# A change to a kernel

A Trainium2 kernel in raw Bass. Each change is traced through the code before it is run; then its result is given, and at the end why.

## The inputs

From the reference program:

~~~python
D_MODEL = 1024
BATCH = 1
SEQ = 256
DEPTH = 1
GRID_W = 64
CTX_LEN = 256
EPS = 1e-6
GROUP_DIM = 64
CONV_GROUPS = 4
CONV_W = CONV_GROUPS * GROUP_DIM
CONV_K = 3
SGU_GROUPS = 4
SGU_W = SGU_GROUPS * GROUP_DIM
CHUNK = 128
NA_HEADS = 8
NA_HEAD_DIM = GROUP_DIM
NA_W = NA_HEADS * NA_HEAD_DIM
NA_KH = 8
NA_KW = 16
MIX_W = CONV_W + SGU_W + NA_W
IN_W = 3 * CONV_W + 2 * SGU_W + 3 * NA_W
PEER_HEADS = 8
PEER_NKEYS = 128
PEER_N = PEER_NKEYS * PEER_NKEYS
PEER_DKEY = 256
PEER_TOPK = 16
TOKEN_BLOCK = 128
kernel_name = "hybrid_conv_sgu_natten_peer_dit"
_drawn_inputs = setup_inputs
def setup_inputs(seed: int = 0) -> dict:
    key = jax.random.key(seed)
    ks = jax.random.split(key, 21)
    D = D_MODEL
    def nrm(k, shape, s):
        return jax.random.normal(k, shape, jnp.float32) * s
    return {
        "x": nrm(ks[0], (BATCH, SEQ, D), 1.0),
        "c": nrm(ks[1], (BATCH, D), 1.0),
        "ctx": nrm(ks[2], (BATCH, CTX_LEN, D), 1.0),
        "c_ctx": nrm(ks[3], (D,), 1.0),
        "ada_w": nrm(ks[4], (DEPTH, D, 6 * D), 0.5 * D ** -0.5),
        "ada_b": nrm(ks[5], (DEPTH, 6 * D), 0.02),
        "norm1_g": 1.0 + nrm(ks[6], (DEPTH, D), 0.05),
        "w_in": nrm(ks[7], (DEPTH, D, IN_W), D ** -0.5),
        "conv_w": nrm(ks[8], (DEPTH, CONV_K, CONV_W), CONV_K ** -0.5),
        "sgu_w": nrm(ks[9], (DEPTH, SGU_GROUPS, CHUNK, CHUNK), CHUNK ** -0.5),
        "sgu_b": 1.0 + nrm(ks[10], (DEPTH, SGU_GROUPS, CHUNK), 0.1),
        "sgu_norm_g": 1.0 + nrm(ks[11], (DEPTH, SGU_W), 0.05),
        "na_rpb": nrm(ks[12], (DEPTH, NA_HEADS, 2 * NA_KH - 1, 2 * NA_KW - 1), 0.2),
        "out_norm_g": 1.0 + nrm(ks[13], (DEPTH, MIX_W), 0.05),
        "w_out": nrm(ks[14], (DEPTH, MIX_W, D), MIX_W ** -0.5),
        "norm2_g": 1.0 + nrm(ks[15], (DEPTH, D), 0.05),
        "peer_wq": nrm(ks[16], (DEPTH, D, PEER_HEADS * PEER_DKEY), D ** -0.5),
        "peer_subkeys": nrm(ks[17], (DEPTH, PEER_HEADS, 2, PEER_NKEYS, PEER_DKEY // 2), (PEER_DKEY // 2) ** -0.5),
        "peer_u": nrm(ks[18], (DEPTH, PEER_N, D), D ** -0.5),
        "peer_v": nrm(ks[19], (DEPTH, PEER_N, D), 0.5),
        "final_norm_g": 1.0 + nrm(ks[20], (D,), 0.05),
    }
def setup_inputs(seed=0):
    import zlib
    import numpy as np
    out = dict(_drawn_inputs(seed))
    spreads = {}
    factors = {'sgu_b': 4.66, 'sgu_norm_g': 6.662, 'na_rpb': 4.662, 'out_norm_g': 2.932, 'norm2_g': 2.743}
    for name, (base, spread) in spreads.items():
        noise = np.random.default_rng([zlib.crc32(name.encode()), seed]).standard_normal(out[name].shape)
        drawn = base * np.exp(spread * noise) if base else spread * noise
        out[name] = __import__('jax').numpy.asarray(drawn.astype(out[name].dtype))
    for name, factor in factors.items():
        out[name] = (out[name] * factor).astype(out[name].dtype)
    return out
~~~

## The kernel

This version passes the check below. Parts that the changes do not touch are left out, as marked.

~~~python
from contextlib import ExitStack
import concourse.bass as bass
from concourse import mybir
F32 = mybir.dt.float32
F32R = mybir.dt.float32r
U32 = mybir.dt.uint32
ALU = mybir.AluOpType
ACT = mybir.ActivationFunctionType
AX = mybir.AxisListType
P = 128
D = 1024
KD = D // P
T = 256
TB = T // P
CTX = 256
KEYS = T + CTX
HEADS, HD = 8, 64
# ... lines 18 to 20 left out
PH = 8
NK = 128
TOPK = 16
LISTS = 2 * PH
BLK = 256
RING = 4
SIDE = 2
NEG = -1.0e30
LOWEST = -3.0e38
# ... lines 30 to 40 left out
MERGE = CHUNKS - GROUPS
A_AT = 8192
SCRATCH = (24576 - A_AT) // ND
EXP_AT = 56
TURN_AT = 72
EARLY = 32
GATHER = 4
WIDE_GATHER = 8
LATE = GROUPS - 1
OUT_BANKS = ((4, 3), (5, 3), (6, 2))
assert A_AT + CHUNKS * ND <= 28672 and EXP_AT < TURN_AT < MERGE
COL_C = 0
COL_ADA_B = COL_C + 2 * KD
COL_N1 = COL_ADA_B + 6 * KD
COL_N2 = COL_N1 + KD
COL_OG = COL_N2 + KD
COL_CONV = COL_OG + KD
COLS = COL_CONV + 3 * CONV_T
# ... lines 59 to 64 stand in the diff
    splits = []
    def ada(b):
        steps.append(("ada", b))
        behind.append(b)
    def turn():
        if behind:
            b = behind.pop(0)
            steps.append(("spread" if b // 4 == G2 else "column", b))
    for i in range(4):
        ada(4 * SC1 + i)
        if i == 0:
            steps.append(("stat1", 0))
        if i == 1:
            steps.append(("in_part", 0))
        ada(4 * SH1 + i)
        turn()
        turn()
        if i == 0:
            steps += [("split", n) for n in range(len(OWN))]
# ... lines 84 to 86 left out
    steps += [("split", len(OWN)), ("in_part", 3)]
    later = [4 * s + b for s in (G1, SH2, SC2) for b in range(4)]
    for b in (4, 3, 1, 2, 0, 5, 6, 7, 8, 9, 10):
        steps.append(("w_in", b))
        splits.append(("w_in", b))
        if b == 3:
            steps.append(("ctx_squares", 0))
        if b == 4:
            steps.append(("split", len(OWN) + 1))
        elif b != 3 and len(splits) + 1 < W_IN_BLOCKS:
# ... lines 97 to 103 left out
        if b in (7, 8):
            ada(later.pop(0))
        if b not in (3, 4, 10):
            ada(later.pop(0))
# ... lines 108 to 114 left out
    pairs = HEADS * TB // 2
    for j in range(pairs + 2):
        if j < pairs:
            steps += [("score_pair", j), ("scores", 2 * j), ("scores", 2 * j + 1)]
        if j < 2:
            ada(later.pop(0))
# ... lines 121 to 143 left out
    ada(4 * G2)
    ada(4 * G2 + 1)
    splits += [("w_q", b) for b in range(PH)]
    for b in range(PH):
        steps.append(("w_q", b))
# ... lines 149 to 155 left out
        elif b >= 3 and b < 6:
            steps.append(("split", q0 + b + 2))
        if b >= 2:
            steps.append(("keys", b - 1))
        if b == 3:
            steps += [("rows_turned", n) for n in range(2)]
        if b in (4, 5):
            ada(4 * G2 + b - 2)
    turn()
    steps.append(("keys", PH - 1))
    return steps, splits
def blocks_of(steps):
    out = []
    for kind, b in steps:
        if kind == "w_out":
            out += [("w_out", n) for n in range(4)]
        elif kind in ("ada", "w_in", "w_q"):
            out.append((kind, b))
# ... lines 174 to 181 stand in the diff
    first_side = early.index(side[0]) - RING + 0.5
    asked = {}
    for n, b in enumerate(early):
        mine = [m for m in early[:n] if m not in OWN and (m in side) == (b in side)]
        depth = SIDE if b in side else RING
        if b in OWN or len(mine) < depth:
            asked[b] = first_side if b in side else -1
        else:
# ... lines 190 to 200 stand in the diff
def row_pace(n):
    before_gates = DOTS - LATE
    if n < EARLY:
        return 10 + 6 * n // 5
    if n < before_gates:
        return row_pace(EARLY - 1) + (3 * (n - EARLY) + 3) // 2
    if n < before_gates + WIDE_GATHER:
        return row_pace(before_gates - 1) + n - before_gates + 1
    return None
def row_fill(n):
    return sum(row_slot(m) == row_slot(n) for m in range(n + 1))
def bank_uses(steps):
    place, used, turn = {}, [0] * 8, [0]
    def put(name, b):
        place[name] = (b, used[b])
        used[b] += 1
    def ring(name, banks=(0, 1, 2, 3)):
        put(name, banks[turn[0] % len(banks)])
        turn[0] += 1
    sections = {SC1: 4, SH1: 5, G1: 6, SH2: 7, SC2: 6}
    for kind, n in steps:
        if kind == "stat1":
            put((kind, n), 7)
        elif kind == "w_in" and n >= 7:
# ... lines 225 to 228 left out
        elif kind == "in_part":
            if n == 0:
                for m, (matrix, b) in enumerate(OWN):
                    put((matrix, b, 0), 6 + m)
        elif (kind, n) in OWN:
            pass
        elif kind == "w_in":
# ... lines 236 to 244 left out
        elif kind == "score_pair":
            for e in range(2):
                put(("scores", 2 * n + e), (4, 2)[n % 2] + e)
# ... lines 248 to 266 left out
        elif kind in ("squares", "split", "weight_rest", "context", "ctx_squares", "yn", "yn_round", "yn_rest", "quarter", "scores", "scaled_h", "x_squares"):
# ... lines 268 to 270 left out
        elif kind == "ada" and n in (4 * G2, 4 * G2 + 1):
            put((kind, n), 4 + n % 2)
        elif kind == "ada" and n in LAST_TWO:
            put((kind, n), n % 2)
        else:
            if (kind, n) == ("w_q", 0):
                turn[0] = 0
            ring((kind, n))
    return place, used
def build(nc, x_t, ctx_t, cols, rows, sgu_gain, final_gain, constants, sgu_wt, bias_mask, ada_w, w_in,
          w_out, w_q, subkeys_t, peer_u_t, peer_u, peer_v, out):
    steps, splits = schedule()
    blocks, rings = blocks_of(steps)
    place, used = bank_uses(steps)
    ring_of = {block: n for ring in rings for n, block in enumerate(ring)}
    sources = {"ada": ada_w, "w_in": w_in, "w_out": w_out, "w_q": w_q}
    v_rows = peer_v.rearrange("(a b) d -> a b d", b=NK)
    q0 = splits.index(("w_q", 0))
    def whole(n):
        return sum(kind != "w_out" for kind, _ in splits[:n + 1])
    def last_read(block_name):
        kind, b = block_name
        if kind == "w_in":
            return ("w_in", b, 1 if b >= 7 else 0)
        return ("w_out", 3) if kind == "w_out" else block_name
    with ExitStack() as stack:
        def sbuf(name, shape, dtype=F32):
            return stack.enter_context(nc.sbuf_tensor(name, shape, dtype))
        def sem(name):
            return stack.enter_context(nc.semaphore(name))
        bank = [stack.enter_context(nc.psum_tensor(f"bank{b}", [P, 512], F32)) for b in range(8)]
        with ExitStack() as views:
            def view(name, size, dtype=F32R):
                return views.enter_context(nc.sbuf_tensor(name, [P, size], dtype))
            view("below_h", 2048)
            h_low = view("h_low", KD * KEYS)
            view("above_h", 13312 - 6144)
            query_hi0 = view("query_hi0", KD * BLK)
            view("below_ring2", 1024)
            ring2_low = view("ring2_low", RING * KD * BLK)
            ring_low = view("ring_low", RING * KD * BLK)
        with ExitStack() as views:
            view("below_own", 8192)
            own_low = view("own_low", len(OWN) * KD * BLK)
        with ExitStack() as views:
            view("below_yn", 2048)
            yn_low = view("yn_low", KD * T)
            out_hi2 = view("out_hi2", KD * BLK)
        A = sbuf("A", [P, 32768])
        A3 = A[:, A_AT:A_AT + CHUNKS * ND].rearrange("p (c t) -> p c t", t=ND)
        at = [0]
        def part(size, start=None):
            if start is not None:
                at[0] = start
            at[0] += size
            return A[:, at[0] - size:at[0]]
# ... lines 327 to 332 left out
        cv_at = at[0]
# ... lines 334 to 336 left out
        SV = part(TB * BLK).rearrange("p (b c) -> p b c", b=TB)
# ... lines 338 to 343 left out
        sg_gain = part(BLK)
        assert at[0] <= 24576
# ... lines 346 to 349 left out
        WR = part(RING * KD * BLK, 24576).rearrange("p (s k n) -> p s k n", s=RING, k=KD)
        own = A[:, 8192:8192 + len(OWN) * KD * BLK].rearrange("p (s k n) -> p s k n", s=len(OWN), k=KD)
        own_lo = own_low[:, :].rearrange("p (s k n) -> p s k n", s=len(OWN), k=KD)
        WR_lo = ring_low[:, :].rearrange("p (s k n) -> p s k n", s=RING, k=KD)
        WR2_lo = ring2_low[:, :].rearrange("p (s k n) -> p s k n", s=RING, k=KD)
        WR2 = A[:, 16384:24576].rearrange("p (s k n) -> p s k n", s=RING, k=KD)
# ... lines 356 to 365 left out
        all_i = A[:, 27648:28160].rearrange("p (n l k) -> p n l k", l=2, k=TOPK)
        all_v = A[:, 28160:28416].rearrange("p (n k) -> p n k", k=TOPK)
        all_p = A[:, 28416:28672].bitcast(U32).rearrange("p (n k) -> p n k", k=TOPK)
        digit = A[:, 26880:27136].bitcast(U32).rearrange("p (l n) -> p l n", l=2)
        expert = A[:, 27136:27264].bitcast(U32)
        h2_rows = A[:, 0:SUBS * D].rearrange("p (s d) -> p s d", s=SUBS)
        turned_tokens = A[:, 15360:16384]
        with ExitStack() as views:
            query_hi2 = view("query_hi2", KD * BLK)
            query_hi3 = view("query_hi3", KD * BLK)
        bias = sbuf("stage", [P, 4, D])
        with ExitStack() as views:
            stage2 = view("stage2", 4 * D, F32)
        BM = bias[:, :, :].rearrange("p s d -> p (s d)").rearrange("p (h b n) -> p h b n", h=HEADS, b=TB)
        side_raw = bias[:, :, :].rearrange("p s d -> p (s d)").rearrange("p (s k n) -> p s k n", s=SIDE, k=KD)
        hi = sbuf("hi", [P, 2, D], F32R)
        lo = sbuf("lo", [P, 2, D], F32R)
        with ExitStack() as views:
            sums = []
# ... lines 385 to 390 stand in the diff
            out_hi3 = view("out_hi3", KD * BLK)
        x1n = sbuf("x1n", [P, TB, D])
        OT = A[:, A_AT:A_AT + KD * ND].rearrange("p (m t) -> p m t", t=ND)
        YN_lo = yn_low[:, :].rearrange("p (k t) -> p k t", k=KD)
        yn_hi = h2_hi
        tile_hi = [t[:, :, :].rearrange("p a b -> p (a b)").rearrange("p (k n) -> p k n", k=KD)
                   for t in (hi, lo)]
        place_hi = [t[:, :].rearrange("p (k n) -> p k n", k=KD) for t in (query_hi0, yn_low, query_hi2, query_hi3)]
        weight_hi = [tile_hi[0], out_hi3[:, :].rearrange("p (k n) -> p k n", k=KD)]
        weight_hi += [tile_hi[(n + 1) % 2] for n in range(2, 13)]
        weight_hi += [t[:, :].rearrange("p (k n) -> p k n", k=KD) for t in (out_hi2, out_hi3)]
        weight_hi += [place_hi[n] for n in (0, 2, 3, 1, 0, 1, 0, 1)]
        hi_free = [None, None, None, splits[0]] + splits[2:W_IN_BLOCKS] + [("w_in", 10), ("w_in", 10)]
# ... lines 404 to 409 stand in the diff
        g2b = sbuf("g2b", [P, D])
        gate_buf = sbuf("gate_buf", [P, 4, GT, NK])
        ONE1 = gate_buf[:, 0:2]
        ONE2 = gate_buf[:, 2:4]
        mrow = gate_buf[:, 0, :, :].rearrange("p (n a) b -> p n (a b)", n=2)
        rinv = gate_buf[:, 2, :, :].rearrange("p a b -> p (a b)")
        root = gate_buf[:, 3, :, :].rearrange("p a b -> p (a b)")
        roots = [root, gate_buf[:, 1, :, :].rearrange("p a b -> p (a b)")]
        fin = gate_buf[:, :, :, :].rearrange("p a b c -> p (a b c)")[:, 0:D]
        choice = sbuf("choice", [P, 3, TB, P])
        choice_t = sbuf("choice_t", [P, 3, ND])
        gelu_buf = choice[:, 0:2, :, :].rearrange("p n b t -> p n (b t)")[:, :, 0:ND]
        row_expert = sbuf("row_expert", [P, SUBS, ROWS], U32)
        row_gate = sbuf("row_gate", [P, SUBS, ROWS])
        row_dot = sbuf("row_dot", [P, SUBS, ROWS])
        con = sbuf("con", [P, 5 * P + 2 + SUB])
        ident, ones, group_ones, iota, row_ones = (con[:, n * P:(n + 1) * P] for n in range(5))
        row_pick = con[:, 5 * P:5 * P + 2]
        fold4 = con[:, 5 * P + 2:5 * P + 2 + SUB]
        colv = sbuf("colv", [P, COLS])
        csil = sbuf("csil", [P, KD, 32])
        exp_first = sbuf("exp_first", [P, 1])
        mod = sbuf("mod", [P, 5, KD, 2])
        gain1 = sbuf("gain1", [P, KD, 2])
        gain2 = sbuf("gain2", [P, KD])
        eps = sbuf("eps", [P, 1])
        gms = sbuf("gms", [P, 3, TB * SGU_G])
        nmax = sbuf("nmax", [P, HEADS * TB])
        psum_ = sbuf("psum_", [P, HEADS * TB])
        pinv = sbuf("pinv", [P, HEADS * TB])
        top_v = sbuf("top_v", [P, TB, 2, TOPK])
        top_i = sbuf("top_i", [P, TB, 2, TOPK], U32)
        gsum = sbuf("gsum", [P, 2, TB * PH])
        fsum = sbuf("fsum", [P, 3, TB * 2])
# ... lines 444 to 449 stand in the diff
        bank_free = [sem(f"bank_free{b}") for b in range(8)]
        dve_done = sem("dve_done")
        weight_rounded, weight_split, h_full, h_rounded, ctx_ready = map(
            sem, ("weight_rounded", "weight_split", "h_full", "h_rounded", "ctx_ready"))
        query_split = sem("query_split")
        quarter_rounded, quarter_split, first_quarter_split = map(
            sem, ("quarter_rounded", "quarter_split", "first_quarter_split"))
        yn_rounded, yn_split = sem("yn_rounded"), sem("yn_split")
        x_summed, ctx_squared, ctx_summed = map(sem, ("x_summed", "ctx_squared", "ctx_summed"))
        silu_zero, silu_ready, sq_ready, root_ready, h_ready, mrow_ready = map(
            sem, ("silu_zero", "silu_ready", "sq_ready", "root_ready", "h_ready", "mrow_ready"))
        proj_ready, sv_ready, svroot_ready, svn_ready = map(
            sem, ("proj_ready", "sv_ready", "svroot_ready", "svn_ready"))
        nmax_ready, exp_ready, prob_ready, pt_ready = map(sem, ("nmax_ready", "exp_ready", "prob_ready", "pt_ready"))
        yr_ready, ys_ready, yroot_ready, yn_ready = map(sem, ("yr_ready", "ys_ready", "yroot_ready", "yn_ready"))
        h2_scaled = sem("h2_scaled")
        x1_ready, x1s_ready, h2_ready, h2_hi_ready, h2_split = map(
            sem, ("x1_ready", "x1s_ready", "h2_ready", "h2_hi_ready", "h2_split"))
        qp_ready, keys_ready = map(sem, ("qp_ready", "keys_ready"))
        eps_ready, gms_ready = sem("eps_ready"), sem("gms_ready")
        stage_full = [sem(f"stage_full{s}") for s in range(SLOTS)]
        u_read, v_read, a_made = map(sem, ("u_read", "v_read", "a_made"))
        expert_ready, gate_in, row_used, row_gelu = map(sem, ("expert_ready", "gate_in", "row_used", "row_gelu"))
        expert_in = [sem(f"expert_in{s}") for s in range(SUBS)]
        row_full = [sem(f"row_full{s}") for s in range(WIDE_GATHER)]
        rows_copied, rows_laid = sem("rows_copied"), sem("rows_laid")
        folded, act_out, dve_out = sem("folded"), sem("act_out"), sem("dve_out")
        ones_made, multiplied, one2_square = map(sem, ("ones_made", "multiplied", "one2_square"))
        topk_step, shifted, exped, choice_ready, scratch_free, turned, choice_t_ready = map(
            sem, ("topk_step", "shifted", "exped", "choice_ready", "scratch_free", "turned", "choice_t_ready"))
        one1_made, one2_made, gates_done, gated = map(sem, ("one1_made", "one2_made", "gates_done", "gated"))
        out_full, fsum_ready, x1s_added = map(sem, ("out_full", "fsum_ready", "x1s_added"))
        fin_in, res_ready, fsq_ready, froot_ready, out_ready, stored = map(
            sem, ("fin_in", "res_ready", "fsq_ready", "froot_ready", "out_ready", "stored"))
        block = stack.enter_context(nc.Block())
        def opened(eng, name):
            b, use = place[name]
            if use:
                eng.wait_ge(bank_free[b], use)
            return bank[b]
        def full(eng, name):
            b, use = place[name]
            eng.wait_ge(bank_full[b], use + 1)
            return bank[b]
        def fill_sem(name):
            return bank_full[place[name][0]]
        def free_sem(name):
            return bank_free[place[name][0]]
        def which(block_name):
            return [block_name in ring for ring in rings].index(True)
# ... lines 500 to 505 stand in the diff
            if block_name in OWN:
                return own_lo[:, OWN.index(block_name)]
            return (WR_lo, WR2_lo)[which(block_name)][:, ring_of[block_name] % RING]
# ... lines 509 to 514 stand in the diff
                eng.wait_ge(ring_full[r][n % depth], 16 * (n // depth + 1))
        @block.sync
        def _(sp):
            sp.dma_start(colv[:, :], cols).then_inc(cols_in, 16)
            sp.dma_start(X1, x_t).then_inc(x_in, 16)
            sp.dma_start(con[:, :], constants).then_inc(consts_in, 16)
# ... lines 521 to 526 stand in the diff
                    if slot >= depth:
                        old = place[last_read(rings[r][slot - depth])]
                        sp.wait_ge(bank_full[old[0]], old[1] + 1)
                    elif r == 1:
                        old = place[("attend", 3)]
                        sp.wait_ge(bank_full[old[0]], old[1] + 1)
                    sp.dma_start(raw((matrix, b)), sources[matrix][b]).then_inc(ring_full[r][slot % depth], 16)
                if n == 2 * RING + 2:
                    sp.dma_start(C0, ctx_t).then_inc(ctx_in, 16)
                if n == 2 * RING + 4:
                    sp.dma_start(sgb_row, rows[:, 0:2 * KEYS].rearrange("a (e n) -> a e n", e=2)).then_inc(gating_in, 16)
                    sp.dma_start(sg_gain, sgu_gain).then_inc(gating_in, 16)
                    sp.dma_start(swt, sgu_wt).then_inc(gating_in, 16)
                if (matrix, b) == ("w_q", PH - 1):
                    old, use = place[("w_q", 2)]
                    sp.wait_ge(bank_full[old], use + 1)
                    for j in range(4):
                        sp.dma_start(stage[j], peer_u_t[j]).then_inc(stage_full[j], 16)
                    old, use = place[("w_out", 3)]
                    sp.wait_ge(bank_full[old], use + 1)
                    for j in range(4, SLOTS):
                        sp.dma_start(stage[j], peer_u_t[j]).then_inc(stage_full[j], 16)
                    sp.wait_ge(rows_copied, 2)
                    for s in range(SUBS):
                        if s == SUBS - 1:
                            old, use = place[("w_q", PH - 1)]
                            sp.wait_ge(bank_full[old], use + 1)
                        for q in range(4):
                            sp.dma_start(h2_rows[q * SUB:(q + 1) * SUB, s, :],
                                         turned_tokens[ND1 + s * SUB:ND1 + (s + 1) * SUB, :]).then_inc(rows_laid, 16)
                if (matrix, b) == ("w_out", 0):
                    for last in rings[2][-SIDE:]:
                        old = place[last]
                        sp.wait_ge(bank_full[old[0]], old[1] + 1)
                    sp.dma_start(BM, bias_mask).then_inc(bias_in, 16)
                    sp.wait_ge(ctx_ready, KD)
                    sp.dma_start(SK, subkeys_t).then_inc(subkeys_in, 16)
                if (matrix, b) == ("w_q", 0):
                    sp.wait_ge(yr_ready, 1)
                    sp.dma_start(g2_row, rows[:, 2 * KEYS:]).then_inc(g2_row_in, 16)
            with sp.Fori(1, CHUNKS // SLOTS) as i:
                for j in range(SLOTS):
                    sp.wait_ge(u_read, i * SLOTS + (j + 1 - SLOTS))
                    sp.dma_start(stage[j], peer_u_t[i * SLOTS + j]).then_inc(stage_full[j], 16)
            for j in range(SLOTS):
                sp.wait_ge(u_read, CHUNKS + j + 1 - SLOTS)
                sp.dma_start(stage[j], v_rows[j]).then_inc(stage_full[j], 16)
            with sp.Fori(1, CHUNKS // SLOTS) as i:
                for j in range(0, SLOTS, 2):
                    sp.wait_ge(v_read, i * SLOTS + (j + 1 - SLOTS))
                    sp.dma_start(stage[j], v_rows[i * SLOTS + j]).then_inc(stage_full[j], 16)
            sp.wait_ge(gates_done, GROUPS)
            sp.dma_start(fin, final_gain).then_inc(fin_in, 16)
            for n in range(2 * TB):
                tb, half = n // 2, slice(n % 2 * 512, n % 2 * 512 + 512)
                sp.wait_ge(out_ready, n + 1)
                sp.dma_start(out[tb * P:(tb + 1) * P, half], x1n[:, tb, half]).then_inc(stored, 16)
            sp.wait_ge(stored, 16 * 2 * TB)
        @block.tensor
        def _(pe):
            def weights(block_name):
                landed(pe, block_name)
                return raw(block_name)
            def split_weights(block_name):
                n = splits.index(block_name)
                if n < q0 + 3:
                    pe.wait_ge(weight_split, whole(n) - len(OWN))
                else:
                    pe.wait_ge(query_split, n - q0 - 2)
                return weight_hi[n], low(block_name)
# ... lines 597 to 609 left out
            def ada(b):
                o = opened(pe, ("ada", b))
                w = weights(("ada", b))
                for k in range(KD):
                    q = slice(32 * (k % 4), 32 * (k % 4) + 32)
                    mm = pe.matmul(o[q, 0:BLK], csil[:, k, :], w[:, k, :], start=(k < 4), stop=(k >= 4),
                                   tile_position=(0, 32 * (k % 4)))
                mm.then_inc(fill_sem(("ada", b)), 1)
            ada_blocks = [b for kind, b in steps if kind == "ada"]
            def column(b):
                s, n = b // 4, ada_blocks.index(b)
# ... lines 621 to 623 left out
                elif b in LAST_TWO:
                    o = opened(pe, ("mod_last", 0)) if b == LAST_TWO[0] else bank[place[("mod_last", 0)][0]]
                else:
                    o = opened(pe, ("mod", s)) if b % 4 == 0 else bank[place[("mod", s)][0]]
# ... lines 628 to 637 left out
            def spread(b):
                n, c = ada_blocks.index(b), b % 4 * BLK
# ... lines 640 to 642 left out
                pe.matmul(o[:, 0:BLK], row_ones, mrow[:, n % 2, :], start=True, stop=False)
                pe.matmul(o[:, 0:BLK], ones[0:1, :], g2_row[:, c:c + BLK], start=False, stop=True)\
                  .then_inc(fill_sem(("spread", b)), 1)
            def in_projection(b):
                w_hi, w_lo = split_weights(("w_in", b))
# ... lines 648 to 653 left out
                if b in (0, 1, 2, 5, 6):
                    o = opened(pe, ("w_in", b, 0))
                    for m in range(2):
                        mm = contract3(o[:, m * T:(m + 1) * T], w(m), h(0, T))
                    mm.then_inc(fill_sem(("w_in", b, 0)), 1)
                elif b in (7, 8):
                    pe.wait_ge(ctx_ready, KD)
                    for m in range(2):
                        o = opened(pe, ("w_in", b, m))
                        for t in (0, T):
                            mm = contract3(o[:, t:t + T], w(m), h(t, T))
                        mm.then_inc(fill_sem(("w_in", b, m)), 1)
                else:
                    for m in range(2):
                        o = opened(pe, ("w_in", b, m))
                        for c in range(2):
                            mm = contract3(o[:, c * BLK:(c + 1) * BLK], h((2 * m + c) * P), all_w)
                        mm.then_inc(fill_sem(("w_in", b, m)), 1)
            def in_part(i):
                (tokens_hi, tokens_lo), (dims_hi, dims_lo) = ((weight_hi[n], low(b)) for n, b in enumerate(OWN))
                pe.wait_ge(own_split, len(OWN) * (i + 1))
                o = [opened(pe, b + (0,)) if i == 0 else bank[place[b + (0,)][0]] for b in OWN]
                for k in (2 * i, 2 * i + 1):
                    pe.wait_ge(h_ready, k + 1)
                    for t in range(2):
# ... lines 679 to 681 left out
                        for n, (lhs, rhs) in enumerate(products):
                            mm = pe.matmul(o[0][:, t * BLK:(t + 1) * BLK], lhs, rhs, start=(k == 0 and t == 0 and n == 0),
                                           stop=(k == KD - 1 and n == 2), skip_group_check=True)
                    if k == KD - 1:
                        mm.then_inc(fill_sem(OWN[0] + (0,)), 1)
# ... lines 687 to 693 left out
                    if k == KD - 1:
                        mm.then_inc(fill_sem(OWN[1] + (0,)), 1)
            def gating():
# ... lines 697 to 703 left out
                for g in range(0, SGU_G, 2):
                    for tb in range(TB):
                        at = (g // 2) * T + tb * P
                        for e in range(2):
                            mm = pe.matmul(o[halves[e], at:at + P], SV[:, tb, (g + e) * HD:(g + e + 1) * HD],
                                           swt[:, g + e, :], start=False, stop=True, skip_group_check=True)
                mm.then_inc(fill_sem(("gating", 0)), 1)
            def score_pair(j):
                hp, tb = j // 2, j % 2
                if j == 0:
                    pe.wait_ge(bias_in, 16)
                    pe.wait_ge(proj_ready, W_IN_BLOCKS - 2)
                o = [opened(pe, ("scores", 2 * j + e)) for e in range(2)]
# ... lines 717 to 719 left out
                for e in range(2):
                    pp = slice(HD * e, HD * e + HD)
                    pe.matmul(o[e][:, :], Q[pp, hp, tb * P:(tb + 1) * P], K[pp, hp, :], start=False, stop=True,
                              skip_group_check=True).then_inc(fill_sem(("scores", 2 * j + e)), 1)
# ... lines 724 to 730 left out
            def attend_pair(j):
                hp, tb = j // 2, j % 2
                name = ("attend", hp)
                o = opened(pe, name) if tb == 0 else bank[place[name][0]]
                if j == 0:
                    pe.wait_ge(proj_ready, W_IN_BLOCKS)
# ... lines 737 to 749 left out
            def out_products(k, dims):
                w = [(weight_hi[splits.index(("w_out", b))], low(("w_out", b))) for b in range(4)]
                pe.wait_ge(yn_split, k + 1)
                for m in dims:
                    name = ("w_out", m // 2)
                    o = opened(pe, name) if k == 0 and m % 2 == 0 else bank[place[name][0]]
# ... lines 756 to 796 left out
            def queries(b):
                w_hi, w_lo = split_weights(("w_q", b))
                o = opened(pe, ("w_q", b))
# ... lines 800 to 814 left out
                mm.then_inc(fill_sem(("w_q", b)), 1)
# ... lines 816 to 826 left out
            for kind, n in steps:
# ... lines 828 to 833 left out
                elif kind == "ada":
                    if n == 4 * SC1:
                        pe.wait_ge(silu_ready, 1)
                    ada(n)
# ... lines 838 to 843 left out
                elif (kind, n) in OWN:
                    pass
                elif kind == "w_in":
# ... lines 847 to 855 left out
                elif kind in ("squares", "split", "weight_rest", "context", "ctx_squares", "yn", "yn_round", "yn_rest", "quarter", "scores", "scaled_h",
# ... lines 857 to 868 left out
                elif kind == "w_q":
# ... lines 870 to 964 left out
        def probs_out(act, v):
            name = ("turned", v)
            o = full(act, name)
# ... lines 968 to 971 left out
        def group_root(act, m):
            name = ("group", m)
            o = full(act, name)
# ... lines 975 to 978 left out
        def _(act):
# ... lines 980 to 989 left out
            def projection(b):
                for half in range(2 if b >= 7 else 1):
                    name = ("w_in", b, half)
                    o = full(act, name)
# ... lines 994 to 1002 left out
                    elif b in (9, 10):
                        ins = act.activation(V[:, 2 * half:2 * half + 2, (b - 9) * BLK:(b - 8) * BLK], two, ACT.Copy)
# ... lines 1005 to 1007 left out
                act.wait_ge(free_sem(name), place[name][1] + 1)
# ... lines 1009 to 1019 left out
            for kind, n in steps:
                if kind == "split":
                    block_name = splits[n]
                    if hi_free[n]:
                        name = hi_free[n]
                        full(act, last_read(name) if name in splits else name)
                    landed(act, block_name)
                    act.activation(weight_hi[n], raw(block_name), ACT.Copy).then_inc(weight_rounded, 1)
# ... lines 1028 to 1032 left out
                elif kind == "quarter":
                    name, kk = ("w_out", n // 4), slice(n % 4 * 2, n % 4 * 2 + 2)
                    if n % 4 == 0:
                        free = hi_free[splits.index(name)]
                        if free:
                            full(act, last_read(free))
                        landed(act, name)
                    act.activation(weight_hi[splits.index(name)][:, kk, :], raw(name)[:, kk, :],
# ... lines 1041 to 1050 left out
                elif kind == "stat1":
                    o = full(act, (kind, n))
                    act.activation(root[:, n * T:(n + 1) * T], o[:, 0:T], ACT.Sqrt, bias=eps[:, :], scale=1.0 / D)\
                       .then_inc(root_ready, 1)
                elif kind == "ada":
                    o = full(act, (kind, n))
                    act.activation(mrow[:, ada_seen % 2, :], o[:, 0:BLK], ACT.Copy).then_inc(mrow_ready, 1)
# ... lines 1058 to 1060 left out
                elif kind == "spread":
                    o = full(act, (kind, n))
                    act.activation(g2b[:, n % 4 * BLK:(n % 4 + 1) * BLK], o[:, 0:BLK], ACT.Copy)\
                       .then_inc(free_sem((kind, n)), 1)
                elif kind == "w_in":
                    projection(n)
                    if n == W_IN_BLOCKS - 1:
                        act.activation(exp_first[:, :], csil[:, 0, 0:1], ACT.Exp)
                elif kind == "scores":
                    o = full(act, (kind, n))
# ... lines 1071 to 1075 left out
                    if n % 2 == 1:
                        for v in range(max(n - 3, 0), n + 1 if n == HEADS * TB - 1 else n - 1):
# ... lines 1078 to 1089 left out
                elif kind == "stat2":
                    o = full(act, (kind, n))
                    act.activation(root[:, 0:T], o[:, 0:T], ACT.Sqrt, bias=eps[:, :], scale=1.0 / D)\
                       .then_inc(root_ready, 1)
                elif kind == "x1_turned":
# ... lines 1095 to 1101 left out
                    for j in range(4):
                        name = (kind, j)
                        o = full(act, name)
                        act.activation(x1n[:, j // 2, (j % 2) * 512:(j % 2) * 512 + 512], o[:, :], ACT.Copy)\
                           .then_inc(free_sem(name), 1)
                elif kind == "rows_turned":
                    o = full(act, (kind, n))
# ... lines 1109 to 1111 left out
                elif kind == "w_q":
                    o = full(act, (kind, n))
# ... lines 1114 to 1117 left out
                elif kind == "keys":
                    o = full(act, (kind, n))
# ... lines 1120 to 1132 left out
            def one2_squares(j, g, reused=True):
                if reused:
                    act.wait_ge(gates_done, g - 1)
                for t in range(GT):
                    last = act.activation(ONE2[:, j % 2, t, :], iota, ACT.Square,
                                          bias=choice_t[:, 0, bass.ds(g * GT + t, 1)])
                last.then_inc(one2_square, 1)
            def one2_rest(j, g):
                act.wait_ge(one2_square, g + 1)
                for t in range(GT):
                    last = act.activation(ONE2[:, j % 2, t, :], ONE2[:, j % 2, t, :], ACT.Relu,
                                          bias=choice_t[:, 2, bass.ds(g * GT + t, 1)], scale=-2.0)
                last.then_inc(one2_made, 1)
# ... lines 1146 to 1198 left out
        def quarter_rest(eng, n):
            name, kk = ("w_out", n // 4), slice(n % 4 * 2, n % 4 * 2 + 2)
            slot = ring_of[name] % RING
            eng.wait_ge(quarter_rounded, n + 1)
            eng.tensor_tensor(WR_lo[:, slot, kk, :], WR[:, slot, kk, :],
                              weight_hi[splits.index(name)][:, kk, :].bitcast(F32), ALU.subtract)\
               .then_inc(first_quarter_split if n < 4 else quarter_split, 1)
        @block.vector
        def _(dve):
# ... lines 1208 to 1216 left out
            def modulation(s, name, first, last):
                o = full(dve, name)
                b = colv[:, COL_ADA_B + s * KD + first:COL_ADA_B + s * KD + last].unsqueeze(2)\
                    .broadcast_to([P, last - first, 2])
                link(dve.tensor_tensor(mod[:, s, first:last, :],
                                       o[:, 2 * first:2 * last].rearrange("p (k v) -> p k v", v=2), b, ALU.add))
                dve.sem_inc(free_sem(name), 1)
            def modulation_part(b):
                s, kk = b // 4, slice(2 * (b % 4), 2 * (b % 4) + 2)
                c = 4 * (b % 4)
                o = full(dve, ("mod_part", b))
# ... lines 1228 to 1244 left out
            def scale_two(i):
# ... lines 1246 to 1248 left out
                dve.wait_ge(weight_rounded, len(OWN))
                for n, b in enumerate(OWN):
# ... lines 1251 to 1268 left out
            def softmax(j):
                for u in (2 * j, 2 * j + 1):
                    o = full(dve, ("scores", u))
                    dve.tensor_reduce(nmax[:, u:u + 1], o[:, :], AX.X, ALU.max, negate=True).then_inc(nmax_ready, 1)
                for v in (2 * j, 2 * j + 1):
                    dve.wait_ge(exp_ready, v + 1)
                    dve.sem_inc(free_sem(("scores", v)), 1)
# ... lines 1276 to 1278 left out
            def attended(j):
                o = full(dve, ("attend", j))
# ... lines 1281 to 1290 left out
            def choose(tb, h, beside):
# ... lines 1292 to 1299 left out
                for n, (e, l) in enumerate(pairs):
                    last = dve.max(top_v[:, e, l, 0:8], lists[n])
                made(last)
                then(1)
                for n, (e, l) in enumerate(pairs):
                    dve.max_index(top_i[:, e, l, 0:8], top_v[:, e, l, 0:8], lists[n])
                    last = dve.match_replace(LS2[:, e, l, :], top_v[:, e, l, 0:8], lists[n], LOWEST)
                made(last)
                then(2)
                for e, l in pairs:
                    last = dve.max(top_v[:, e, l, 8:16], LS2[:, e, l, :])
                made(last)
                then(3)
                for e, l in pairs:
                    last = dve.max_index(top_i[:, e, l, 8:16], top_v[:, e, l, 8:16], LS2[:, e, l, :])
                made(last)
                for e in range(2):
                    last = dve.tensor_tensor(CND[:, e, :].rearrange("p (a b) -> p a b", b=TOPK),
                                             top_v[:, e, 0, :].unsqueeze(2).broadcast_to([P, TOPK, TOPK]),
                                             top_v[:, e, 1, :].unsqueeze(1).broadcast_to([P, TOPK, TOPK]), ALU.add)
                made(last)
                then(4)
                dve.tensor_copy(all_i[:, best[0]:best[0] + 2, :, :], top_i[:, :, :, :])
                for e, n in enumerate(best):
                    last = dve.max(all_v[:, n, 0:8], CND[:, e, :])
                made(last)
                then(5)
                for e, n in enumerate(best):
                    dve.max_index(all_p[:, n, 0:8], all_v[:, n, 0:8], CND[:, e, :])
                    last = dve.match_replace(CN2[:, e, :], all_v[:, n, 0:8], CND[:, e, :], LOWEST)
                made(last)
                then(6)
                for e, n in enumerate(best):
                    last = dve.max(all_v[:, n, 8:16], CN2[:, e, :])
                made(last)
                then(7)
                for e, n in enumerate(best):
                    last = dve.max_index(all_p[:, n, 8:16], all_v[:, n, 8:16], CN2[:, e, :])
                made(last)
# ... lines 1339 to 1389 left out
            for kind, n in steps:
                if kind == "group" and n < 2:
                    group_reciprocal(n)
                elif kind == "split":
                    if len(OWN) <= n <= q0:
# ... lines 1395 to 1425 left out
                elif (kind, n) == ("w_in", 3):
# ... lines 1427 to 1434 left out
                    dve.tensor_tensor(SV, SV, sg_gain.unsqueeze(1).broadcast_to([P, TB, BLK]), ALU.mult)\
                       .then_inc(svn_ready, 1)
                elif (kind, n) == ("w_in", 5):
                    dve.wait_ge(proj_ready, 5)
                    o = full(dve, ("gating", 0))
# ... lines 1440 to 1463 left out
                elif kind == "group":
                    group_reciprocal(n)
                    if n == 3:
                        norm(6)
                        norm(7)
                elif kind == "w_out":
                    for b in range(4):
                        name = ("w_out", b)
                        o = full(dve, name)
                        for m in range(2):
                            k = 2 * b + m
                            ins = dve.scalar_tensor_tensor(X1[:, k, :], o[:, m * T:(m + 1) * T], mod[:, G1, k, 0:1],
                                                           X1[:, k, :], ALU.mult, ALU.add)
                        ins.then_inc(x1_ready, 1)
                        dve.wait_ge(x1_ready, b + 1)
                        dve.sem_inc(free_sem(name), 1)
                elif kind == "stat2":
                    dve.wait_ge(root_ready, 3)
# ... lines 1482 to 1487 stand in the diff
                                                     ALU.mult, ALU.mult).then_inc(h2_scaled, 1)
                        if k >= LAG:
                            dve.wait_ge(h2_hi_ready, k - LAG + 1)
                            m = k - LAG
                            dve.tensor_tensor(h2_lo[:, m, :], H2[:, m, :], h2_hi[:, m, :].bitcast(F32),
                                              ALU.subtract).then_inc(h2_split, 1)
                elif kind == "quarter":
                    if n < 4:
                        quarter_rest(dve, n)
                elif kind == "yn_rest" or kind == "yn":
                    for k in (n,) if kind == "yn_rest" else (2 * n, 2 * n + 1):
                        dve.wait_ge(yn_rounded, k + 1)
                        dve.tensor_tensor(YN_lo[:, k, :], YN[:, k, :], yn_hi[:, k, :].bitcast(F32), ALU.subtract)\
                           .then_inc(yn_split, 1)
                elif kind == "keys" and n % 2 == 1 and n < PH - 1:
                    dve.wait_ge(keys_ready, n + 1)
                    choose(TB - 1, n - 1, lambda at: None)
                    name_experts(n - 1)
# ... lines 1506 to 1529 left out
            choose(TB - 1, PH - 2, lambda at: None)
            name_experts(PH - 2)
            shift(TB - 1)
            for h in range(0, PH, 2):
                choose(0, h, lambda at: row() if h > 0 or at > 6 else None)
# ... lines 1535 to 1621 left out
        def _(pool):
# ... lines 1623 to 1633 left out
            for n in range(q0 + 3, q0 + PH):
                slot = ring_of[splits[n]] % RING
# ... lines 1636 to 1685 left out
def kernel(**inputs):
# ... lines 1687 to 1695 left out
    def in_blocks(a):
        return np.ascontiguousarray(a.reshape(KD, P, -1, BLK).transpose(2, 1, 0, 3))
# ... lines 1698 to 1702 left out
    rows = np.concatenate([np.broadcast_to(gating_bias, (2, 2, TB, P)).reshape(-1), one["ada_b"][G2 * D:]])[None]
# ... lines 1704 to 1709 left out
    bias_mask = np.full((HEADS, T, T), NEG, np.float32)
    bias_mask[:, inside] = one["na_rpb"][:, dr[inside], dc[inside]]
    bias_mask = bias_mask.reshape(HEADS, TB, P, T).transpose(2, 0, 1, 3)
    arrays = {
# ... lines 1714 to 1717 left out
        "sgu_gain": np.broadcast_to(one["sgu_norm_g"], (P, BLK)),
# ... lines 1719 to 1723 left out
        "w_in": in_blocks(one["w_in"]),
        "w_out": in_blocks(one["w_out"]),
        "w_q": in_blocks(one["peer_wq"]),
# ... lines 1727 to 1739 left out
~~~

## The check

Each version is built for the chip and then run in the instruction-level simulator with its race detector on. The run must end, and the outputs must be finite and agree with the reference within bounds. A version can fail by a data race, a semaphore race, a deadlock, NaN or inf, wrong values, a read of memory that it has not written, or a refusal by the build. The simulator fills memory that was never written with NaN and refuses most reads of bytes that still belong to an earlier tile. The race detector takes semaphore waits and drains, with what follows from them, as order. Queue order serves between TensorE's matmuls and transposes, except in the row-tile case below; on another engine it does not order a compute instruction's write after an earlier compute instruction's read, whatever the distance. It also counts as data races, when nothing orders them, two engines on one PSUM bank and 32-partition quadrant, reads included; two matmuls from different row tiles of one tiling mode into one bank and quadrant; and two Pool instructions in which different Q7 cores both read or both write the same 16 partitions, the cores being counted from each operand's start partition. A wait on an engine's compute instruction covers its earlier compute instructions. Most reads of SBUF or PSUM bytes last written under another tensor's name are refused, padding included.

## Change 1, to the kernel above

~~~diff
--- before.py
+++ after.py
@@ -59,6 +59,7 @@
 SH1, SC1, G1, SH2, SC2, G2 = range(6)
 W_IN_BLOCKS = 11
 OWN = (("w_in", 4), ("w_in", 3))
+ASIDE = ("ada", 4 * G2)
 def schedule():
     steps = [("x_squares", 0)]
     behind = []
@@ -174,8 +175,8 @@
     out = [b for b in out if b not in OWN]
     for n, b in enumerate(OWN):
         out.insert(2 + n, b)
-    waiting = [("ada", 4 * G2), ("ada", 4 * G2 + 1)]
-    out = [b for b in out if b not in waiting]
+    waiting = [("ada", 4 * G2 + 1)]
+    out = [b for b in out if b not in waiting and b != ASIDE]
     out_first = out.index(("w_out", 0))
     early = out[:out_first]
     side = [("ada", 4 * s + b) for s in (G1, SH2, SC2) for b in range(4)][:10]
@@ -190,11 +191,12 @@
             asked[b] = early.index(mine[-depth])
     early = sorted(early, key=lambda b: asked[b])
     out = early + out[out_first:]
-    at = out.index(("w_q", 2))
+    at = out.index(("w_q", RING - 1)) + 1
     out[at:at] = waiting
+    out.insert(out.index(("w_q", 0)), ASIDE)
     first = out.index(("w_q", 0))
     second = [b for b in out[first:] if b not in waiting]
-    return out, [[b for b in out if b not in second and b not in OWN and b not in side], second, side]
+    return out, [[b for b in out if b not in second + side and b not in OWN and b != ASIDE], second, side]
 LAST_TWO = (4 * SC2 + 2, 4 * SC2 + 3)
 def row_slot(n):
     return n % GATHER if n < EARLY else (n - EARLY) % WIDE_GATHER
@@ -385,6 +387,9 @@
             for n in range(SUBS):
                 sums.append(view(f"sum{n}", D, F32))
             last_row = view("last_row", D, F32)
+        with ExitStack() as views:
+            view("below_aside", KD * T)
+            aside_raw = view("aside_raw", KD * BLK, F32)
         h2_hi = sbuf("h2_hi", [P, KD, T], F32R)
         h2_lo = sbuf("h2_lo", [P, KD, T], F32R)
         with ExitStack() as views:
@@ -404,6 +409,7 @@
         hi_free += [None, ("scores", HEADS * TB - 1), ("scores", HEADS * TB - 1), ("w_out", 3)]
         hi_free += [("w_q", 0), ("w_q", 3), ("w_q", 4), ("w_q", 5)]
         h_hi = (h2_hi, h2_lo)
+        aside = aside_raw[:, :].rearrange("p (k n) -> p k n", k=KD)
         stage = [bias[:, j, :] for j in range(4)] + [stage2[:, j * D:(j + 1) * D] for j in range(4)]
         gathered = [A[:, a:a + D] for a in (3072, 6144, 7168)] + [last_row[:, :]]
         gathered += [A[:, a:a + D] for a in (28672, 29696, 30720, 31744)]
@@ -444,6 +450,7 @@
         consts_in, x_in, ctx_in, cols_in, gating_in, bias_in, subkeys_in, g2_row_in = map(
             sem, ("consts_in", "x_in", "ctx_in", "cols_in", "gating_in", "bias_in", "subkeys_in", "g2_row_in"))
         own_split = sem("own_split")
+        aside_full = sem("aside_full")
         own_full = [sem(f"own_full{n}") for n in range(len(OWN))]
         ring_full = [[sem(f"ring{r}_full{s}") for s in range((RING, RING, SIDE)[r])] for r in range(3)]
         bank_full = [sem(f"bank_full{b}") for b in range(8)]
@@ -500,6 +507,8 @@
         def raw(block_name):
             if block_name in OWN:
                 return own[:, OWN.index(block_name)]
+            if block_name == ASIDE:
+                return aside
             r = which(block_name)
             return (WR, WR2, side_raw)[r][:, ring_of[block_name] % (RING, RING, SIDE)[r]]
         def low(block_name):
@@ -509,6 +518,8 @@
         def landed(eng, block_name):
             if block_name in OWN:
                 eng.wait_ge(own_full[OWN.index(block_name)], 16)
+            elif block_name == ASIDE:
+                eng.wait_ge(aside_full, 16)
             else:
                 n, r = ring_of[block_name], which(block_name)
                 depth = (RING, RING, SIDE)[r]
@@ -521,6 +532,10 @@
             for n, (matrix, b) in enumerate(blocks):
                 if (matrix, b) in OWN:
                     sp.dma_start(raw((matrix, b)), sources[matrix][b]).then_inc(own_full[OWN.index((matrix, b))], 16)
+                elif (matrix, b) == ASIDE:
+                    old = place[("w_in", W_IN_BLOCKS - 1, 1)]
+                    sp.wait_ge(bank_full[old[0]], old[1] + 1)
+                    sp.dma_start(aside, sources[matrix][b]).then_inc(aside_full, 16)
                 else:
                     slot, r = ring_of[(matrix, b)], which((matrix, b))
                     depth = (RING, RING, SIDE)[r]
@@ -1482,6 +1497,7 @@
                     dve.sem_inc(free_sem(("stat2", 0)), 1)
                     link(dve.reciprocal(rinv[:, 0:T], root[:, 0:T]))
                     LAG = 3
+                    full(dve, ASIDE)
                     for k in range(KD + LAG):
                         if k < KD:
                             dve.scalar_tensor_tensor(H2[:, k, :], X1[:, k, :], gain2[:, k:k + 1], rinv[:, 0:T],
~~~

### Trace

1. The diff in order.
   - New name `ASIDE = ("ada", 4 * G2)`, that is ("ada", 20).
   - `blocks_of`: `waiting` shrinks to ("ada", 21), which moves from before w_q 2 to just after w_q 3. ASIDE goes just before w_q 0. The ring 0 list excludes ASIDE.
   - New view `aside_raw`, KD*BLK F32 columns, placed after a KD*T spacer; `aside` is its reshape.
   - New semaphore `aside_full`; `raw` and `landed` get a branch for it.
   - SP: ASIDE waits for the full count of ("w_in", 10, 1), then is loaded.
   - DVE, stat2: `full(dve, ASIDE)` before the loop that writes `h2_lo`.

2. Placement. The `sums` views are closed before the new stack opens, so `below_aside` starts where `h2_hi` will start. It covers 8*256 = 2048 columns, exactly `h2_hi`. `aside_raw` then covers 2048 columns, 8 KiB per partition, exactly `h2_lo`. It ends where `x1n` begins, so `out_hi3` (w_out 3's high part, at the `x1n` bytes) is untouched. Peak SBUF does not grow. The printed semaphores number roughly 135 with the new one, under the 256 on the core, of which some are reserved.

3. Name and dtype. SP writes `aside`, a view of `aside_raw`. PE reads it through `weights` -> `landed` -> `raw`, under the same name. `aside_raw` is F32, like `A` and `csil`, so the `ada` matmul keeps its operand types. Its slice `w[:, k, :]` is [128, 256] for k = 0 to 7, all loaded by a [P, KD, BLK] block. The wait is `aside_full` >= 16 with one DMA adding 16, matching the skill's DMA page on full completion counts.

4. Ring 0 by hand. The early blocks outside OWN and side are 8 of SC1/SH1, 9 of w_in and 2 of LAST_TWO: 19 blocks, indices 0 to 18. w_out 0 to 3 take 19 to 22, slots 3, 0, 1, 2. Formerly ada 20 had index 23 (slot 3) and ada 21 had 24 (slot 0). Now ada 21 has index 23, slot 3, fill 16*(23//4+1) = 96. SP waits on `rings[0][19]` = w_out 0, whose `last_read` is ("w_out", 3), so all reads of the low part in slot 3 are over. PE's `landed` computes the same slot and the same 96. No count is off by one.

5. Later users of slot 3, A[30720:32768]. `gathered` rows 6 and 7 lie there, as they did over ada 20 before. PE reads ada 21 before w_q 0, and those gathers begin only with row 32, which depends on experts chosen from the queries. Slots 0 and 1, with `digit`, `expert` and `all_i`, lose a block rather than gain one. This closes on PE's order and the query chain.

6. Ring 1. `first = out.index(("w_q", 0))` lies behind ASIDE, so `second` is w_q 0-4, ada 22, w_q 5, ada 23, w_q 6, w_q 7. That is unchanged; w_q 4 (slot index 4) still waits for w_q 0. ASIDE is in no ring and `which` is never called for it: `raw`, `landed` and the SP branch all test it first. `low` is not called for ada blocks.

7. SP progress. The order is w_out 0-3, ASIDE, w_q 0-3, ada 21, w_q 4. ASIDE waits for the last w_in product, which needs only earlier DMAs. w_q 0-3 wait for ("attend", 3). After w_q 0 the `g2_row` load waits for `yr_ready`. ada 21 waits for w_out 3, which needs w_out blocks issued before it. w_q 4 waits for w_q 0 on PE, which follows ada 21 on PE, already issued. No cycle on this queue. The special cases at n = 10 and n = 12 are in the early part and do not shift.

8. Is `h2_lo` free when ASIDE is written? `h_hi = (h2_hi, h2_lo)`, so it holds the high part of the context tokens. The PE readers end with block 10: in the last branch `h((2 * m + c) * P)` reaches token 384 at m = 1, c = 1, and `mm.then_inc` on half 1 follows. SP's wait covers that and earlier PE work. PE waited for `ctx_ready` at b = 7; the increments themselves are in lines left out, but PE consumes the split context, so its producers come before. `yn_hi = h2_hi` uses the other tile. The printed weight places are `hi`, `lo`, `out_hi2`, `out_hi3` and the query views; none is `h2_lo`. Where the squares go is left out.

9. Is the write to `h2_lo` at stat2 ordered after PE's read of ASIDE? The first write is at k = 3, m = 0. `full(dve, ASIDE)` waits for bank 4's full count of use + 1, incremented by the last of the 8 matmuls. These lie in four row and column tiles, but the skill's TensorE page says matmuls start and complete in program order, so the increment covers all 8. The DMA's write is ordered before it through PE's `aside_full` wait. Closed.

10. Can the DVE wait close a cycle? PE must reach ada 20 without anything DVE does after this line. ada 20 stands before w_q 0, and `h2_split` is needed by the queries, after it. ("ada", 20) opens bank 4, whose previous user must be freed. w_out banks are freed in DVE's w_out step, before stat2; the stat2 bank is freed by `dve.sem_inc(free_sem(("stat2", 0)), 1)`, above the new wait.

11. One candidate remains: x1_turned. ACT copies its four banks, and the rounding that follows `h2_scaled` may stand in lines 1095-1101, before those copies. If x1_turned used bank 4 before ada 20, PE would wait for ACT, ACT for DVE and DVE for PE. The bank assignments for x1_turned are left out. Bank 4 or 5 was chosen explicitly for ada 20 and 21, apart from the 0-3 ring. Nothing printed puts x1_turned in bank 4; this stays the residual risk.

12. The neighbouring DVE line `link(dve.reciprocal(...))` is unaffected, and `full` adds only a wait. The bank 4 count is raised only by PE in its order, so `wait_ge` cannot be met by a different increment. ACT's `mrow` copies keep step order.

13. Weighing: no certain fault appears. The riskiest new access is DVE's overwrite of `h2_lo` while PE might still read `aside_raw`, closed by `full(dve, ASIDE)`; its mirror, the DMA into `h2_lo`, is closed by `sp.wait_ge(bank_full[old[0]], old[1] + 1)`. The forecast is a pass, with a deadlock through bank 4 as the main alternative.

Verdict before the run: it passes the check (chance of passing: 75 in 100).

### Result

The version passed the check. It also gave the right result on a Trainium2 chip.

## Why change 1 passed

A near version read memory that it had not written, or went out of bounds:

~~~text
RuntimeError: Attempt to read data for sbuf tensor stage (id: 21) accessed memory that's potentially conflicting with
  - query_hi2 (line 305, 
~~~

From that version to this one (the hunks that bear on the fault; 4 others are left out):

~~~diff
--- before.py
+++ after.py
@@ -175,6 +176,6 @@
     for n, b in enumerate(OWN):
         out.insert(2 + n, b)
-    waiting = [("ada", 4 * G2), ("ada", 4 * G2 + 1)]
-    out = [b for b in out if b not in waiting]
+    waiting = [("ada", 4 * G2 + 1)]
+    out = [b for b in out if b not in waiting and b != ASIDE]
     out_first = out.index(("w_out", 0))
     early = out[:out_first]
@@ -191,10 +192,10 @@
     early = sorted(early, key=lambda b: asked[b])
     out = early + out[out_first:]
-    at = out.index(("w_q", 0))
+    at = out.index(("w_q", RING - 1)) + 1
     out[at:at] = waiting
-    side += waiting
+    out.insert(out.index(("w_q", 0)), ASIDE)
     first = out.index(("w_q", 0))
     second = [b for b in out[first:] if b not in waiting]
-    return out, [[b for b in out if b not in second and b not in OWN and b not in side], second, side]
+    return out, [[b for b in out if b not in second + side and b not in OWN and b != ASIDE], second, side]
 LAST_TWO = (4 * SC2 + 2, 4 * SC2 + 3)
 def row_slot(n):
@@ -387,4 +388,7 @@
                 sums.append(view(f"sum{n}", D, F32))
             last_row = view("last_row", D, F32)
+        with ExitStack() as views:
+            view("below_aside", KD * T)
+            aside_raw = view("aside_raw", KD * BLK, F32)
         h2_hi = sbuf("h2_hi", [P, KD, T], F32R)
         h2_lo = sbuf("h2_lo", [P, KD, T], F32R)
@@ -406,4 +410,5 @@
         hi_free += [("w_q", 0), ("w_q", 3), ("w_q", 4), ("w_q", 5)]
         h_hi = (h2_hi, h2_lo)
+        aside = aside_raw[:, :].rearrange("p (k n) -> p k n", k=KD)
         stage = [bias[:, j, :] for j in range(4)] + [stage2[:, j * D:(j + 1) * D] for j in range(4)]
         gathered = [A[:, a:a + D] for a in (3072, 6144, 7168)] + [last_row[:, :]]
@@ -502,4 +508,6 @@
             if block_name in OWN:
                 return own[:, OWN.index(block_name)]
+            if block_name == ASIDE:
+                return aside
             r = which(block_name)
             return (WR, WR2, side_raw)[r][:, ring_of[block_name] % (RING, RING, SIDE)[r]]
@@ -523,8 +533,9 @@
                 if (matrix, b) in OWN:
                     sp.dma_start(raw((matrix, b)), sources[matrix][b]).then_inc(own_full[OWN.index((matrix, b))], 16)
+                elif (matrix, b) == ASIDE:
+                    old = place[("w_in", W_IN_BLOCKS - 1, 1)]
+                    sp.wait_ge(bank_full[old[0]], old[1] + 1)
+                    sp.dma_start(aside, sources[matrix][b]).then_inc(aside_full, 16)
                 else:
-                    if (matrix, b) == rings[2][-SIDE]:
-                        old = place[("scores", HEADS * TB - 1)]
-                        sp.wait_ge(bank_full[old[0]], old[1] + 1)
                     slot, r = ring_of[(matrix, b)], which((matrix, b))
                     depth = (RING, RING, SIDE)[r]
@@ -1487,4 +1498,5 @@
                     link(dve.reciprocal(rinv[:, 0:T], root[:, 0:T]))
                     LAG = 3
+                    full(dve, ASIDE)
                     for k in range(KD + LAG):
                         if k < KD:
~~~

The tight place is `h2_lo`, whose bytes `aside_raw` now borrows. Before the load, SP waits on `place[("w_in", W_IN_BLOCKS - 1, 1)]`, so PE's last projection read of `h_hi` is over. Before the split tokens overwrite it, `full(dve, ASIDE)` waits for PE's last product on that block. PE itself waits on `aside_full`.

In the near version `side += waiting` put ("ada", 20) at index 10 of a two-slot ring: slot 0 of `stage`, columns 0 to 2047. `query_hi2` is a view over those same columns. It is the second of the eight w_q places, so ACT rounds ("w_q", 1) into it, and `hi_free` holds ACT back only until ("scores", 15). The near version's SP load waited for those same scores. Nothing printed kept ACT off until PE had read ada 20. The message names `stage` and `query_hi2`; the reader was likely PE's ada 20 matmul.

The deciding rule is the check's: most reads of bytes last written under another tensor's name are refused. Here ada 20 sits in `h2_lo`'s bytes and ada 21 in ring 0 slot 3, so neither shares bytes with `query_hi2`.

The trace in hindsight. Steps 8 and 9 decide it: both edges of the borrowed tile are closed by waits.
- Step 5, "begin only with row 32": `row_slot` first gives slots 6 and 7 at rows 38 and 39.
- Step 5, "Slots 0 and 1, with `digit`, `expert` and `all_i`, lose a block": only slot 0 loses one (ada 21 was index 24); those buffers lie in slot 1.
- Step 9, "four row and column tiles": `tile_position=(0, 32 * (k % 4))` gives four column tiles in one row position.
- Step 8, "The printed weight places are `hi`, `lo`, `out_hi2`, `out_hi3` and the query views": `place_hi` also holds `yn_low`, which serves three of the w_q blocks. It is not `h2_lo` either, so the conclusion stands.

Steps 8, 10 and 11 rested partly on left-out lines. The pass settles the deadlock doubt of step 11, and the chip's right result agrees. The trace never examined the overlap of `stage` with `query_hi2`.

To carry over. When a prefetched block is moved into borrowed bytes, list every view over those bytes, and check that the load waits for the old tenant's last reader and the next writer waits for the block's reader.
